# A change to a kernel

A Trainium2 kernel in raw Bass. Each change is traced through the code before it is run; then its result is given, and at the end why.

## The inputs

From the reference program:

~~~python
D_MODEL = 1024
BATCH = 1
SEQ = 256
DEPTH = 1
EPS = 1e-6
NEG_INF = -1e30
FORCE_BONUS = 1e4
NSA_HEADS = 8
NSA_KV_GROUPS = 2
NSA_HPG = NSA_HEADS // NSA_KV_GROUPS
NSA_HEAD_DIM = 64
CMP_BLOCK = 32
CMP_STRIDE = 16
CMP_HIDDEN = 128
SEL_BLOCK = 64
SEL_TOPK = 16
N_LOCAL_FORCED = 2
WINDOW = 512
SEL_Q_CHUNK = 64
Q_BLOCK = 128
MLA_HEADS = 8
MLA_Q_LORA = 256
MLA_KV_LORA = 128
MLA_NOPE_DIM = 64
MLA_ROPE_DIM = 32
MLA_V_DIM = 64
ROPE_THETA = 10000.0
PEER_HEADS = 8
PEER_N_KEYS = 128
PEER_N_EXPERTS = PEER_N_KEYS * PEER_N_KEYS
PEER_QUERY_DIM = 256
PEER_TOPK = 16
PEER_TOKEN_CHUNK = 256
NSA_Q_W = NSA_HEADS * NSA_HEAD_DIM
NSA_KV_W = NSA_KV_GROUPS * NSA_HEAD_DIM
NSA_GATE_W = 3 * NSA_HEADS
MLA_OUT_W = MLA_HEADS * MLA_V_DIM
IN_SPLITS = (NSA_Q_W, NSA_KV_W, NSA_KV_W, NSA_KV_W, NSA_KV_W, NSA_KV_W, NSA_KV_W, NSA_GATE_W,
             MLA_Q_LORA, MLA_KV_LORA, MLA_ROPE_DIM, D_MODEL, D_MODEL)
IN_WIDTH = sum(IN_SPLITS)
~~~

The reference program's inputs, by name, type and shape:

~~~text
x: float32 [1, 256, 1024]
positions: int32 [1, 256]
norm1_g: float32 [1, 1024]
w_in: float32 [1, 1024, 3768]
nsa_cmp_pos_k: float32 [1, 32, 64]
nsa_cmp_w1_k: float32 [1, 2048, 128]
nsa_cmp_w2_k: float32 [1, 128, 64]
nsa_cmp_pos_v: float32 [1, 32, 64]
nsa_cmp_w1_v: float32 [1, 2048, 128]
nsa_cmp_w2_v: float32 [1, 128, 64]
mla_q_norm_g: float32 [1, 256]
mla_kv_norm_g: float32 [1, 128]
mla_w_uq: float32 [1, 256, 768]
mla_w_ukv: float32 [1, 128, 1024]
w_branch_nsa: float32 [1, 512, 1024]
w_branch_mla: float32 [1, 512, 1024]
w_out: float32 [1, 1024, 1024]
norm2_g: float32 [1, 1024]
peer_w_query: float32 [1, 1024, 2048]
peer_sub_keys_1: float32 [1, 128, 128]
peer_sub_keys_2: float32 [1, 128, 128]
peer_expert_down: float32 [1, 16384, 1024]
peer_expert_up: float32 [1, 16384, 1024]
norm_f_g: float32 [1024]
~~~

## The kernel

This version passes the check below. Parts that the changes do not touch are left out, as marked.

~~~python
from contextlib import ExitStack
import numpy as np
import concourse.bass as bass
from concourse import mybir
F32 = mybir.dt.float32
U32 = mybir.dt.uint32
I32 = mybir.dt.int32
ALU = mybir.AluOpType
ACT = mybir.ActivationFunctionType
AXX = mybir.AxisListType.X
P = 128
DM = 1024
TOK = 256
NT = TOK // P
KC = DM // P
HD = 64
NH = 8
NCMP = TOK // 16
ROPE = 32
QKW = HD + ROPE
NK = 128
TOP = 16
EPS = 1e-6
NEG = -1e30
LOWEST = -3e38
GELU_C = 0.044715
# ... lines 27 to 35 stand in the diff
    512, 640, 768, 896, 1024, 1152, 1280, 1304, 1720)
MLA_W = 416
CHUNKS = [(C_CQ, MLA_W), (C_KCMP, 512), (C_KWIN, 280), (0, 512)] + [(C_GN + 512 * c, 512) for c in range(4)]
CHUNK_UNITS = (2, 7, 10, 14, 16, 18, 20, 22)
class Steps:
    def __init__(self, eng, sem):
        self.eng, self.sem, self.n, self.turn = eng, sem, 0, 0
    def link(self, ins):
        ins.then_inc(self.sem, 1)
        self.n += 1
        self.eng.wait_ge(self.sem, self.turn + self.n)
    def mark(self, ins):
        ins.then_inc(self.sem, 1)
        self.n += 1
    def wait(self):
        self.eng.wait_ge(self.sem, self.turn + self.n)
def bc(ap, dims):
    return bass.AP(ap.tensor, ap.offset, [list(ap.ap[0])] + [list(d) for d in dims])
def block_program(nc, a, out):
    ctx = ExitStack()
    with ctx:
        def sb(name, words, dt=F32):
            return ctx.enter_context(nc.sbuf_tensor(name, [P, words], dt))
        def sem(name):
            return ctx.enter_context(nc.semaphore(name))
        region_q = sb("region_q", 16384)
        region_w = sb("region_w", 16384)
        x_sb = sb("x_sb", 2048)
        gates = sb("gates", 4096)
        xT = sb("xT", 2048)
        oT = sb("oT", 2048)
        g2b = sb("g2b", 1024)
        pool_bd = sb("pool_bd", 6400)
        ident = sb("ident", 128)
        skT = sb("skT", 256)
        g1c = sb("g1c", 8)
        gmc = sb("gmc", 3)
# ... lines 73 to 79 stand in the diff
            if len(dims) == 2:
                return v.rearrange("p (a b) -> p a b", a=dims[0])
            if len(dims) == 3:
# ... lines 83 to 85 left out
        gt = view(gates, 0, 2, 2048)
        xTv = view(xT, 0, 8, 256)
        gfb = view(xT, 0, 1024)
        oTv = view(oT, 0, 8, 256)
# ... lines 90 to 107 left out
        wq = view(region_q, 0, KC, 2048)
# ... lines 109 to 132 left out
        ring_dn = view(region_w, 0, RING, 1024)
        ring_up = view(region_w, 8192, RING, 1024)
        at[0] = 0
        def in_b(*dims):
            v = view(pool_bd, at[0], *dims)
            at[0] += int(np.prod(dims))
            return v
# ... lines 140 to 144 left out
        vml = in_b(2, 512)
        peT = in_b(3, 256)
        VBD = in_b(512)
        nsag = sb("nsag", 48)
        kcT = sb("kcT", 32)
        biasC = sb("biasC", 256)
        maskC = sb("maskC", 32)
        blkmask = sb("blkmask", 8)
        PTc = sb("PTc", 256)
        coef = sb("coef", 64)
        sums = sb("sums", 56)
# ... lines 156 to 163 stand in the diff
        cand = in_b(256)
        scrap2 = in_b(256)
        hot = in_b(512)
        ts_v = in_b(TOP)
        ab_f = in_b(2, TOP)
        r12 = in_b(2, TOP)
        soft = [in_b(TOP) for _ in range(2)]
# ... lines 171 to 185 stand in the diff
        win_q_in = sem("win_q_in")
        g1_in = sem("g1_in")
        vec_in, mla_w_in, cmp_w_in, g2_in, sk_sem, pos_in = (sem(n) for n in (
            "vec_in", "mla_w_in", "cmp_w_in", "g2_in", "sk_sem", "pos_in"))
        wbn_in, wbm_in, wo_in, wq_in, gf_in = (sem(n) for n in ("wbn_in", "wbm_in", "wo_in", "wq_in", "gf_in"))
# ... lines 191 to 193 left out
        rstd1, rstd_mla, rstd2, rstd3 = (sem(n) for n in ("rstd1", "rstd_mla", "rstd2", "rstd3"))
# ... lines 195 to 212 left out
        ot_mm, ot_cp = sem("ot_mm"), sem("ot_cp")
        y_mm, y_used, merged = sem("y_mm"), sem("y_used"), sem("merged")
        mg_mm, mg_cp, wo_mm, h_ready = sem("mg_mm"), sem("mg_cp"), sem("wo_mm"), sem("h_ready")
# ... lines 216 to 230 stand in the diff
        def heads(kind, j):
            return (2 * j, 2 * j + 1) if kind == "mla" else (j, 4 + j)
        GATE_MM = 4 * NT * KC
# ... lines 234 to 236 left out
        def gate_tanh(act, v):
            c, t = v // 2, v % 2
            act.wait_ge(a_mm, 14 + v + 1)
            act.activation(gt[:, t, 512 * c:512 * (c + 1)], banks[6 + v % 2][:, :], ACT.Tanh, scale=0.5).then_inc(a_cp, 1)
# ... lines 241 to 253 stand in the diff
            return gt[:, t, DM + half * 512:DM + (half + 1) * 512]
        cols = [slice(half * 512, (half + 1) * 512) for half in range(2)]
        block = ctx.enter_context(nc.Block())
        @block.sync
        def _(sp):
# ... lines 259 to 270 left out
            for t in range(2):
                sp.dma_start(xs[:, t, :], a["x"][tok_rows[t], :]).then_inc(x_in[t], 16)
# ... lines 273 to 276 left out
            for k in range(2):
                sp.dma_start(w_uqn[:, k, :].rearrange("p (h c) -> p h c", h=NH), uq[:, k, :, 0:HD]).then_inc(mla_w_in, 16)
                sp.dma_start(w_uqp[:, k, :].rearrange("p (h c) -> p h c", h=NH), uq[:, k, :, HD:QKW]).then_inc(mla_w_in, 16)
            sp.dma_start(w_uk.rearrange("p (h c) -> p h c", h=NH), ukv[:, :, 0:HD]).then_inc(mla_w_in, 16)
            sp.dma_start(w_uv.rearrange("p (h c) -> p h c", h=NH), ukv[:, :, HD:2 * HD]).then_inc(mla_w_in, 16)
# ... lines 282 to 315 left out
        def _(pool):
# ... lines 317 to 336 left out
            for t in range(2):
                cols = maskM[:, t * P:t * P + (t + 1) * P]
# ... lines 339 to 344 left out
            for h in range(NH - 1, -1, -1):
                own.link(pool.tensor_scalar(out=biasN[:, h, :], in0=biasN[:, 0, :], scalar1=-(2.0 ** -(h + 1)), scalar2=None, op0=ALU.mult))
                for t in range(2):
                    cols = biasN[:, h, t * P:t * P + (t + 1) * P]
# ... lines 349 to 355 left out
            for t in range(2):
                cols = maskC[:, t * 16:(t + 1) * 16]
# ... lines 358 to 361 left out
                for h in range(NH - 1, -1, -1):
                    cols = biasC[:, t * P + h * 16:t * P + (h + 1) * 16]
                    own.link(pool.tensor_scalar(out=cols, in0=biasC[:, t * P:t * P + 16], scalar1=-(2.0 ** -(h + 1)), scalar2=None, op0=ALU.mult))
                    own.link(pool.affine_select(out=cols, in_=cols, compare_op=ALU.is_ge, fill=NEG, base=t * P - 31,
# ... lines 366 to 371 left out
            pool.engine_nop().then_inc(mask_ready, 1)
            def rstd_h(t):
                pool.wait_ge(ssq2, 2 * t + 2)
                own.link(pool.tensor_tensor(out=stat[:, 16 + t:17 + t], in0=stat[:, 32 + 2 * t:33 + 2 * t],
# ... lines 376 to 449 stand in the diff
        @block.scalar
        def _(act):
            own = Steps(act, own_act)
            def copy(out_, in_, scale=1.0):
                return act.activation(out_, in_, ACT.Copy, scale=scale)
            act.wait_ge(x_in[1], 16)
            act.activation(gt[:, 1, DM:2 * DM], xs[:, 1, :], ACT.Square, accum_out=stat[:, 1:2]).then_inc(ssq[1], 1)
# ... lines 457 to 472 left out
            for t in range(2):
                act.activation(rope[:, t, 0:8, :], mla_tok[:, t, 0:256].rearrange("p (a b) -> p a b", a=8), ACT.Square,
                               accum_out=stat[:, 4 + 2 * t:5 + 2 * t]).then_inc(ssq_mla, 1)
                act.activation(rope[:, t, 8:12, :], mla_tok[:, t, 256:384].rearrange("p (a b) -> p a b", a=4), ACT.Square,
                               accum_out=stat[:, 5 + 2 * t:6 + 2 * t]).then_inc(ssq_mla, 1)
# ... lines 478 to 483 left out
            for t in range(2):
                a_unit(8 + t, val[1][:, t, :], P)
                act.activation(nsag[:, t * 24:(t + 1) * 24], banks[6 + (8 + t) % 2][:, P:P + 24], ACT.Tanh, scale=0.5).then_inc(a_cp, 1)
# ... lines 487 to 489 left out
            copy(skT[:, :], banks[3][:, 0:256]).then_inc(sk_cp, 1)
# ... lines 491 to 508 left out
            copy(kcT[:, :], banks[2][:, 0:32]).then_inc(kc_cp, 1)
            for t in range(2):
                act.wait_ge(sc_max, t + 1)
                act.activation(Sc[:, t * P:(t + 1) * P], Sc[:, t * P:(t + 1) * P], ACT.Exp).then_inc(sc_exp, 1)
            gate_tanh(act, 1)
            done = 2
            for n, (kind, t, j) in enumerate(UNITS):
# ... lines 516 to 518 left out
                K = (t + 1) * P
                for e, h in enumerate(heads(kind, j)):
                    at_sum = (n // 4) * 8 + h
                    act.activation(P_sb[n % 2][:, e, 0:K], S_sb[n % 2][:, e, 0:K], ACT.Exp,
                                   bias=mxs[:, 4 * (n % 2) + 2 + e:4 * (n % 2) + 3 + e],
                                   accum_out=sums[:, at_sum:at_sum + 1]).then_inc(p_ready, 1)
# ... lines 525 to 530 left out
            for b in range(4):
                act.wait_ge(ot_mm, b + 1)
                t, part = b % 2, b // 2
                copy(oTv[:, 4 * part:4 * part + 4, tok_rows[t]], banks[b][:, :].rearrange("p (a b) -> p a b", a=4)).then_inc(ot_cp, 1)
            def mergedT_copy(t):
                for half in range(2):
                    act.wait_ge(mg_mm, 2 * t + half + 1)
                    copy(xTv[:, 4 * half:4 * half + 4, tok_rows[t]],
                         banks[mg_bank(t, half)][:, :].rearrange("p (a b) -> p a b", a=4)).then_inc(mg_cp, 1)
            def square_h(t):
                for half in range(2):
                    act.wait_ge(h_ready, 2 * t + half + 1)
                    at_sum = 32 + 2 * t + half
                    act.activation(normed(t, half), xs[:, t, cols[half]], ACT.Square, accum_out=stat[:, at_sum:at_sum + 1]).then_inc(ssq2, 1)
            def normedT_copy(t):
                for half in range(2):
# ... lines 547 to 615 stand in the diff
                               accum_out=stat[:, 28 + half:29 + half]).then_inc(ssq3, 1)
        @block.vector
        def _(dve):
# ... lines 619 to 621 left out
            dve.tensor_tensor_reduce(out=gt[:, 0, DM:2 * DM], in0=xs[:, 0, :], in1=xs[:, 0, :], scale=1.0, scalar=0.0,
                                     op0=ALU.mult, op1=ALU.add, accum_out=stat[:, 0:1]).then_inc(ssq[0], 1)
            for t in range(2):
                dve.wait_ge(rstd1, t + 1)
                dve.tensor_scalar(out=gt[:, t, 0:DM], in0=xs[:, t, :], scalar1=stat[:, 2 + t:3 + t], scalar2=None, op0=ALU.mult).then_inc(xn_ready, 1)
            dve.wait_ge(g1_in, 16)
            for n in range(4):
                t, half = n // 2, n % 2
                dve.wait_ge(xt_mm, n + 1)
                dve.tensor_tensor(out=xTv[:, 4 * half:4 * half + 4, tok_rows[t]],
                                  in0=banks[2 + n % 2][:, :].rearrange("p (a b) -> p a b", a=4),
                                  in1=bc(g1c[:, 4 * half:4 * half + 1], [[1, 4], [0, P]]), op=ALU.mult).then_inc(xt_cp, 1)
# ... lines 634 to 756 left out
            for n in range(N + 3):
# ... lines 758 to 764 left out
                if n < N:
                    kind, t, j = UNITS[n]
                    K = (t + 1) * P
# ... lines 768 to 770 left out
                    for e, h in enumerate(heads(kind, j)):
                        bias = maskM[:, t * P:t * P + K] if kind == "mla" else biasN[:, h, t * P:t * P + K]
                        m = 4 * (n % 2) + e
                        dve.tensor_tensor_reduce(out=S_sb[n % 2][:, e, 0:K], in0=banks[n % 2][:, e * K:(e + 1) * K], in1=bias,
                                                 scale=1.0, scalar=LOWEST, op0=ALU.add, op1=ALU.max, accum_out=mxs[:, m:m + 1]).then_inc(own_dve, 1)
# ... lines 776 to 784 left out
            def gated(t, n):
                dve.wait_ge(y_mm, 4 * t + n + 1)
                part = gt[:, t, n * 512:(n + 1) * 512]
                dve.tensor_tensor(out=part, in0=part, in1=banks[y_bank(t, n)][:, :], op=ALU.mult).then_inc(y_used, 1)
            def merge(t, half):
                dve.wait_ge(y_used, 4 * t + half + 3)
                part = gt[:, t, cols[half]]
                dve.tensor_tensor(out=part, in0=part, in1=normed(t, half), op=ALU.add).then_inc(merged, 1)
            def residual(t):
                for half in range(2):
                    dve.wait_ge(wo_mm, 2 * t + half + 1)
                    part = xs[:, t, cols[half]]
                    dve.tensor_tensor(out=part, in0=part, in1=banks[wo_bank(t, half)][:, :], op=ALU.add).then_inc(h_ready, 1)
            def norm2(t):
                dve.wait_ge(rstd2, t + 1)
                for half in range(2):
                    dve.scalar_tensor_tensor(out=normed(t, half), in0=xs[:, t, cols[half]], scalar=stat[:, 18 + t:19 + t],
                                             in1=g2b[:, cols[half]], op0=ALU.mult, op1=ALU.mult).then_inc(xt2_ready, 1)
            for n in range(3):
                gated(0, n)
            merge(0, 0)
            gated(0, 3)
            merge(0, 1)
            dve.wait_ge(g2_in, 16)
            residual(0)
# ... lines 810 to 916 stand in the diff
                own.n += 2
                dve.wait_ge(own_dve, own.n)
            def add_row(k, at=slice(0, DM)):
                return dve.scalar_tensor_tensor(out=xs[:, 1, at], in0=ring_up[:, k % RING, at], scalar=cof[1][:, k:k + 1],
                                                in1=xs[:, 1, at], op0=ALU.mult, op1=ALU.add)
# ... lines 922 to 931 stand in the diff
                link(add_row(k))
            add_y(1)
            k = ADDED[-1]
            dve.wait_ge(up_in[k % RING], (2 * LAST + 1 + k // RING) * 16)
            for half in range(2):
                add_row(k, cols[half]).then_inc(hy_ready, 1)
            dve.wait_ge(rstd3, 2)
            for half in range(2):
                norm_f(1, cols[half])
        @block.tensor
        def _(pe):
            idn = ident[:, :]
            def mm(out_, lhsT, rhs, start=True, stop=True):
                return pe.matmul(out_, lhsT, rhs, start=start, stop=stop)
            own = Steps(pe, own_pe)
            def tr(out_, in_):
                return pe.transpose(out_, in_, idn)
# ... lines 949 to 974 left out
            def arrived(c):
# ... lines 976 to 1084 left out
            def scores(n):
                kind, t, j = UNITS[n]
                K = (t + 1) * P
# ... lines 1088 to 1180 left out
            def w_out(t):
                pe.wait_ge(mg_cp, 2 * t + 2)
                for half in range(2):
                    for k in range(KC):
                        last = mm(banks[wo_bank(t, half)][:, :], xTv[:, k, tok_rows[t]], wo[:, k, half * 512:(half + 1) * 512], k == 0, k == KC - 1)
                    last.then_inc(wo_mm, 1)
            def normedT(t):
                for half in range(2):
                    pe.wait_ge(xt2_ready, 2 * t + half + 1)
                    for k in range(4):
# ... lines 1191 to 1234 stand in the diff
            branch(0, 0)
            pe.wait_ge(pt_cp, N)
            outputT(3)
# ... lines 1238 to 1240 left out
            pe.wait_ge(wo_in, 16)
            w_out(0)
            branch(1, 0)
# ... lines 1244 to 1289 stand in the diff
          "wb_mla": "w_branch_mla", "w_out": "w_out", "norm2_g": "norm2_g", "w_query": "peer_w_query",
          "sub_keys_1": "peer_sub_keys_1", "sub_keys_2": "peer_sub_keys_2", "expert_down": "peer_expert_down",
          "expert_up": "peer_expert_up", "norm_f_g": "norm_f_g", "x": "x", "positions": "positions"}
def kernel(**inputs):
    import concourse.bacc as bacc
    from concourse.bass_utils import run_bass_kernel_spmd as run
# ... lines 1296 to 1307 left out
~~~

## The check

Each version is built for the chip and then run in the instruction-level simulator with its race detector on. The run must end, and the outputs must be finite and agree with the reference within bounds. A version can fail by a data race, a semaphore race, a deadlock, NaN or inf, wrong values, a read of memory that it has not written, or a refusal by the build. The simulator fills memory that was never written with NaN and refuses most reads of bytes that still belong to an earlier tile.

## Change 1, to the kernel above

~~~diff
--- before.py
+++ after.py
@@ -27,9 +27,11 @@
 GELU_S = float(np.sqrt(2.0 / np.pi))
 RING = 8
 SLOTS = TOP
-DVE_LINKS = 46
-LOOPS = NH - 1
-LAST = 2 * LOOPS + 1
+STEPS = 2 * NH
+LAST = STEPS - 1
+DIAGS = SLOTS
+LAG = 5
+PICKS = 4
 ADDED = (9, 11, 14, 15)
 WEIGHED = [k for k in range(SLOTS) if k not in ADDED]
 C_KCMP, C_VCMP, C_KSEL, C_VSEL, C_KWIN, C_VWIN, C_GATE, C_CQ, C_GN = (
@@ -73,7 +75,10 @@
         stat = sb("stat", 64)
         io16 = sb("io16", 16)
         o_mla1 = sb("o_mla1", 512)
-        banks = [ctx.enter_context(nc.psum_tensor(f"bank{i}", [P, 512], F32)) for i in range(8)]
+        banks = [ctx.enter_context(nc.psum_tensor(f"bank{i}", [P, 512], F32)) for i in range(4)]
+        xn_ps = ctx.enter_context(nc.psum_tensor("xn_ps", [P, DM], F32))
+        banks += [xn_ps[:, 0:512], xn_ps[:, 512:DM]]
+        banks += [ctx.enter_context(nc.psum_tensor(f"bank{i}", [P, 512], F32)) for i in (6, 7)]
         def view(t, at, *dims):
             n = int(np.prod(dims))
             v = t[:, at:at + n]
@@ -156,8 +161,8 @@
         mxs = sb("mxs", 8)
         assert at[0] <= 6400, at[0]
         at[0] = 0
-        q_tok = [in_b(256) for _ in range(2)]
-        q_T = [in_b(256) for _ in range(2)]
+        q_tok = in_b(256)
+        q_T = in_b(256)
         top_v = in_b(2, TOP)
         top_if = in_b(2, TOP)
         scrap = in_b(256)
@@ -171,15 +176,13 @@
         hdn = in_b(TOP)
         gel = in_b(3, TOP)
         cof = [in_b(TOP) for _ in range(2)]
-        diag = in_b(RING, P)
+        diag = in_b(DIAGS, P)
         d_stat = in_b(16)
         assert at[0] <= 6400
         top_i = sb("top_i", 32, U32)
         pos_i = sb("pos_i", 16, U32)
         ab_i = sb("ab_i", 32, U32)
-        chosen = [sb(f"chosen{t}", TOP, U32) for t in range(2)]
-        idx_dn = [sb(f"idx_dn{t}", TOP, U32) for t in range(2)]
-        idx_up = [sb(f"idx_up{t}", TOP, U32) for t in range(2)]
+        chosen = [sb(f"chosen{b}", TOP, U32) for b in range(PICKS)]
         pos_i32 = sb("pos_i32", 2, I32)
         x_in = [sem(f"x_in{t}") for t in range(2)]
         win_in = [sem(f"win_in{b}") for b in range(2)]
@@ -216,15 +219,13 @@
         ssq2, xt2_ready, xt2_mm, xt2_cp = sem("ssq2"), sem("xt2_ready"), sem("xt2_mm"), sem("xt2_cp")
         q_mm, q_cp, qt_mm, qt_cp, key_mm = (sem(n) for n in ("q_mm", "q_cp", "qt_mm", "qt_cp", "key_mm"))
         keys_read, top_ready, exp_ready, soft_ready = (sem(n) for n in ("keys_read", "top_ready", "exp_ready", "soft_ready"))
-        chosen_ready, chosen_taken = sem("chosen_ready"), sem("chosen_taken")
+        chosen_ready = sem("chosen_ready")
         dn_in = [sem(f"dn_in{r}") for r in range(RING)]
         up_in = [sem(f"up_in{r}") for r in range(RING)]
         dn_used, up_used = sem("dn_used"), sem("up_used")
         poly_ready, tanh_ready, cof_ready, diag_ready = (sem(n) for n in ("poly_ready", "tanh_ready", "cof_ready", "diag_ready"))
-        y_zero, y_started, y_done = sem("y_zero"), sem("y_started"), sem("y_done")
+        xn_in = sem("xn_in")
         hy_ready, ssq3, out_ready, out_sem = sem("hy_ready"), sem("ssq3"), sem("out_ready"), sem("out_sem")
-        pass_pool = sem("pass_pool")
-        pass_dve = sem("pass_dve")
         own_pe = sem("own_pe")
         own_dve, own_act, own_pool = sem("own_dve"), sem("own_act"), sem("own_pool")
         UNITS = [(kind, t, j) for kind in ("sel", "win", "mla") for t in range(2) for j in range(4)]
@@ -241,13 +242,17 @@
         def view_trig_in(v):
             return v[:, 3:5, :].rearrange("p c (t f) -> p c t f", t=2)
         def mg_bank(t, half):
-            return ((4, 5), (7, 2))[t][half]
+            return ((4, 5), (0, 1))[t][half]
         def xt2_bank(t, half):
-            return ((4, 5), (7, 6))[t][half]
+            return ((4, 5), (2, 3))[t][half]
         def wo_bank(t, half):
-            return 2 * (1 - t) + half
+            return 2 + half
         def y_bank(t, n):
-            return ((4, 6, 7, 5), (0, 1, 7, 3))[t][n]
+            return ((4, 6, 7, 5), (0, 1, 2, 3))[t][n]
+        def tile_of(s):
+            return s // NH
+        def expert_bank(s, half):
+            return 2 * tile_of(s) + half
         w_in = a["w_in"]
         tok_rows = [slice(t * P, (t + 1) * P) for t in range(2)]
         def normed(t, half):
@@ -376,74 +381,37 @@
                                             in1=stat[:, 33 + 2 * t:34 + 2 * t], op=ALU.add))
                 rstd(stat[:, 18 + t:19 + t], stat[:, 16 + t:17 + t], DM).then_inc(rstd2, 1)
             rstd_h(0)
-            def take(t, s):
-                pool.wait_ge(chosen_ready, s + 1)
-                pool.sem_inc(pass_pool, 1)
-                pool.tensor_copy(idx_dn[t][:, :], chosen[t][:, :]).then_inc(chosen_taken, 1)
-                pool.wait_ge(chosen_taken, s + 1)
-                pool.sem_inc(pass_pool, 1)
-            def keep(t):
-                own.link(pool.tensor_copy(idx_up[t][:, :], idx_dn[t][:, :]))
-                pool.sem_inc(pass_pool, 1)
-            def gather(ring, arrived, used, table, idx, k, s, first):
-                if not (first and k < RING):
-                    pool.wait_ge(used, s * SLOTS + k - RING + 1)
-                    pool.sem_inc(pass_pool, 1)
+            def gather(ring, arrived, table, k, s):
                 pool.indirect_dma_start(
                     out=ring[:, k % RING, :], out_offset=None, in_=table,
-                    in_offset=bass.IndirectOffsetOnAxis(ap=idx[:, k:k + 1], axis=0)).then_inc(arrived[k % RING], 16)
-            def down(t, k, s, first=False):
-                gather(ring_dn, dn_in, dn_used, a["expert_down"], idx_dn[t], k, s, first)
-            def up(t, k, s, first=False):
-                gather(ring_up, up_in, up_used, a["expert_up"], idx_up[t], k, s, first)
-            take(0, 0)
+                    in_offset=bass.IndirectOffsetOnAxis(ap=chosen[s % PICKS][:, k:k + 1], axis=0)).then_inc(arrived[k % RING], 16)
+            def down(n):
+                s, k = n // SLOTS, n % SLOTS
+                if k == 0:
+                    pool.wait_ge(chosen_ready, s + 1)
+                if n >= RING:
+                    pool.wait_ge(dn_used, n - RING + 1)
+                gather(ring_dn, dn_in, a["expert_down"], k, s)
+            def up(n):
+                s, k = n // SLOTS, n % SLOTS
+                if n >= RING:
+                    pool.wait_ge(up_used, n - RING + 1)
+                gather(ring_up, up_in, a["expert_up"], k, s)
             pool.wait_ge(y_mm, 6)
-            for k in range(SLOTS):
-                if k == RING // 2:
+            for n in range(SLOTS + LAG):
+                if n == RING // 2:
                     pool.wait_ge(y_mm, 8)
-                down(0, k, 0, first=True)
-            rstd_h(1)
+                down(n)
             pool.wait_ge(wo_mm, 4)
-            keep(0)
-            for k in range(SLOTS):
-                up(0, k, 0, first=True)
-            take(1, 1)
-            for k in range(SLOTS):
-                down(1, k, 1)
-            keep(1)
-            for k in range(RING):
-                up(1, k, 1)
-            take(0, 2)
-            for k in range(SLOTS):
-                down(0, k, 2)
-                if k >= SLOTS - RING:
-                    up(1, k, 1)
-            n0 = own.n
-            with pool.Fori(1, LOOPS) as i:
-                own.turn = (i - 1) * 2
-                own.n = n0
-                keep(0)
-                take(1, 2 * i + 1)
-                for k in range(SLOTS):
-                    down(1, k, 2 * i + 1)
-                    up(0, k, 2 * i)
-                keep(1)
-                take(0, 2 * i + 2)
-                for k in range(SLOTS):
-                    down(0, k, 2 * i + 2)
-                    up(1, k, 2 * i + 1)
-            own.turn, own.n = 0, n0 + 2 * (LOOPS - 1)
-            keep(0)
-            take(1, LAST)
-            for k in range(SLOTS):
-                down(1, k, LAST)
-                up(0, k, LAST - 1)
-            keep(1)
-            for k in range(SLOTS):
-                if k == 10:
+            for n in range(STEPS * SLOTS):
+                if n == SLOTS:
+                    rstd_h(1)
+                if n == 10 * SLOTS:
                     pool.wait_ge(ssq3, 1)
                     rstd(stat[:, 26:27], stat[:, 24:25], DM).then_inc(rstd3, 1)
-                up(1, k, LAST)
+                up(n)
+                if n + SLOTS + LAG < STEPS * SLOTS:
+                    down(n + SLOTS + LAG)
             pool.wait_ge(ssq3, 3)
             own.link(pool.tensor_tensor(out=stat[:, 25:26], in0=stat[:, 28:29], in1=stat[:, 29:30], op=ALU.add))
             rstd(stat[:, 27:28], stat[:, 25:26], DM).then_inc(rstd3, 1)
@@ -547,69 +515,67 @@
                     act.wait_ge(xt2_mm, 2 * t + half + 1)
                     copy(oTv[:, 4 * half:4 * half + 4, tok_rows[t]],
                          banks[xt2_bank(t, half)][:, :].rearrange("p (a b) -> p a b", a=4)).then_inc(xt2_cp, 1)
-            def query_copy(t, p):
+            def fill_xn(t):
+                for half in range(2):
+                    if t == 0:
+                        act.wait_ge(xt2_cp, 2)
+                    else:
+                        act.wait_ge(dn_used, NH * SLOTS)
+                    copy(xn_ps[:, cols[half]], normed(t, half)).then_inc(xn_in, 1)
+            def query_copy(p):
                 act.wait_ge(q_mm, p + 1)
-                copy(q_tok[t], banks[4][:, t * 256:(t + 1) * 256]).then_inc(q_cp, 1)
-            def queryT_copy(t, p):
+                copy(q_tok, banks[6][:, 0:256]).then_inc(q_cp, 1)
+            def queryT_copy(p):
                 act.wait_ge(qt_mm, p + 1)
-                copy(q_T[t], banks[5][:, t * 256:(t + 1) * 256]).then_inc(qt_cp, 1)
-            def softmax_exp(t, p):
+                copy(q_T, banks[6][:, 256:512]).then_inc(qt_cp, 1)
+            def softmax_exp(p):
                 act.wait_ge(top_ready, p + 1)
-                act.activation(soft[t], ts_v, ACT.Exp, bias=d_stat[:, 0:1], accum_out=d_stat[:, 1:2]).then_inc(exp_ready, 1)
+                act.activation(soft[p % 2], ts_v, ACT.Exp, bias=d_stat[:, 0:1], accum_out=d_stat[:, 1:2]).then_inc(exp_ready, 1)
             def gelu_tanh(s):
                 act.wait_ge(poly_ready, s + 1)
                 act.activation(gel[:, 1, :], gel[:, 0, :], ACT.Tanh, scale=GELU_S).then_inc(tanh_ready, 1)
-            def diagonal(t, k, s, first=False):
+            def diagonal(k, s):
                 if k == 0:
                     act.wait_ge(cof_ready, s + 1)
-                if not (first and k < RING):
-                    act.wait_ge(up_used, s * SLOTS + k - RING + 1)
-                act.activation(diag[:, k % RING, :], ident[:, :], ACT.Copy, scale=cof[t][:, k:k + 1]).then_inc(diag_ready, 1)
-            def half_step(t_up, s, prepare):
-                if prepare:
-                    query_copy(t_up, s + 2)
-                for k in range(SLOTS):
-                    if k == 4 and prepare:
-                        queryT_copy(t_up, s + 2)
-                    if k == 12 and prepare:
-                        softmax_exp(t_up, s + 2)
-                    diagonal(t_up, k, s)
-                gelu_tanh(s + 1)
+                if s > 0:
+                    act.wait_ge(up_used, (s - 1) * SLOTS + k + 1)
+                act.activation(diag[:, k, :], ident[:, :], ACT.Copy, scale=cof[s % 2][:, k:k + 1]).then_inc(diag_ready, 1)
             mergedT_copy(0)
             square_h(0)
             normedT_copy(0)
-            query_copy(0, 0)
-            queryT_copy(0, 0)
-            softmax_exp(0, 0)
+            query_copy(0)
+            queryT_copy(0)
+            fill_xn(0)
+            query_copy(1)
+            queryT_copy(1)
+            softmax_exp(0)
             mergedT_copy(1)
-            square_h(1)
-            normedT_copy(1)
+            softmax_exp(1)
+            query_copy(2)
+            queryT_copy(2)
             gelu_tanh(0)
-            act.wait_ge(y_started, 1)
-            for k in range(RING):
-                diagonal(0, k, 0, first=True)
-            query_copy(1, 1)
-            queryT_copy(1, 1)
-            for k in range(RING, SLOTS):
-                if k == 8:
-                    softmax_exp(1, 1)
-                if k == 10:
-                    query_copy(0, 2)
-                if k == 11:
-                    queryT_copy(0, 2)
-                diagonal(0, k, 0, first=True)
-            softmax_exp(0, 2)
-            gelu_tanh(1)
-            half_step(1, 1, True)
-            with act.Fori(1, LOOPS) as i:
-                half_step(0, 2 * i, True)
-                half_step(1, 2 * i + 1, True)
-            half_step(0, LAST - 1, False)
-            for k in WEIGHED:
-                if k == RING:
+            for s in range(LAST):
+                for k in range(SLOTS):
+                    diagonal(k, s)
+                if s == 0:
+                    query_copy(3)
+                    queryT_copy(3)
+                    square_h(1)
+                if s == 2:
+                    normedT_copy(1)
+                if s == NH + 1:
                     act.wait_ge(hy_ready, 1)
                     act.activation(gt[:, 0, 0:DM], xs[:, 0, :], ACT.Square, accum_out=stat[:, 24:25]).then_inc(ssq3, 1)
-                diagonal(1, k, LAST)
+                if s + 2 < STEPS:
+                    softmax_exp(s + 2)
+                if s + 4 < STEPS:
+                    query_copy(s + 4)
+                    queryT_copy(s + 4)
+                gelu_tanh(s + 1)
+                if s + 1 == NH - 1:
+                    fill_xn(1)
+            for k in WEIGHED:
+                diagonal(k, LAST)
             for half in range(2):
                 act.wait_ge(hy_ready, half + 2)
                 act.activation(gt[:, 1, cols[half]], xs[:, 1, cols[half]], ACT.Square,
@@ -810,107 +776,87 @@
             norm2(0)
             gated(1, 0)
             def top16(*searches):
-                def then(make):
-                    for search in searches:
-                        own.mark(make(*search))
-                    ready()
-                def ready():
-                    own.wait()
-                    dve.sem_inc(pass_dve, 1)
-                then(lambda values, index, src, scratch: dve.max(values[:, 0:8], src))
+                for values, index, src, scratch in searches:
+                    own.mark(dve.max(values[:, 0:8], src))
+                yield
+                own.wait()
                 for values, index, src, scratch in searches:
                     own.mark(dve.match_replace(scratch, values[:, 0:8], src, LOWEST))
                 for values, index, src, scratch in searches:
-                    dve.max_index(index[:, 0:8], values[:, 0:8], src)
-                ready()
-                then(lambda values, index, src, scratch: dve.max(values[:, 8:16], scratch))
-                then(lambda values, index, src, scratch: dve.max_index(index[:, 8:16], values[:, 8:16], scratch))
-            def choose(t, p):
+                    own.mark(dve.max_index(index[:, 0:8], values[:, 0:8], src))
+                yield
+                own.wait()
+                for values, index, src, scratch in searches:
+                    own.mark(dve.max(values[:, 8:16], scratch))
+                yield
+                own.wait()
+                for values, index, src, scratch in searches:
+                    own.mark(dve.max_index(index[:, 8:16], values[:, 8:16], scratch))
+                yield
+            def choose(p):
+                at_key = (p % 2) * 256
                 dve.wait_ge(key_mm, p + 1)
-                dve.sem_inc(pass_dve, 1)
-                top16(*[(top_v[:, half, :], top_i[:, half * TOP:(half + 1) * TOP],
-                         banks[6][:, t * 256 + half * NK:t * 256 + (half + 1) * NK], scrap[:, half * NK:(half + 1) * NK])
-                        for half in range(2)])
+                yield from top16(*[(top_v[:, half, :], top_i[:, half * TOP:(half + 1) * TOP],
+                                    banks[7][:, at_key + half * NK:at_key + (half + 1) * NK], scrap[:, half * NK:(half + 1) * NK])
+                                   for half in range(2)])
+                own.wait()
                 dve.tensor_copy(top_if.rearrange("p a b -> p (a b)"), top_i[:, :]).then_inc(keys_read, 1)
-                link(dve.tensor_tensor(out=cand.rearrange("p (a b) -> p a b", a=TOP), in0=bc(top_v[:, 0, 0:1], [[1, TOP], [0, TOP]]),
-                                       in1=bc(top_v[:, 1, 0:1], [[0, TOP], [1, TOP]]), op=ALU.add))
-                dve.sem_inc(pass_dve, 1)
-                top16((ts_v, pos_i, cand, scrap2))
+                own.mark(dve.tensor_tensor(out=cand.rearrange("p (a b) -> p a b", a=TOP), in0=bc(top_v[:, 0, 0:1], [[1, TOP], [0, TOP]]),
+                                           in1=bc(top_v[:, 1, 0:1], [[0, TOP], [1, TOP]]), op=ALU.add))
+                yield
+                own.wait()
+                if p > 0:
+                    dve.wait_ge(exp_ready, p)
+                yield from top16((ts_v, pos_i, cand, scrap2))
+                own.wait()
                 dve.tensor_scalar(out=d_stat[:, 0:1], in0=ts_v[:, 0:1], scalar1=-1.0, scalar2=None, op0=ALU.mult).then_inc(top_ready, 1)
-                dve.tensor_scalar(out=ab_i[:, 0:TOP], in0=pos_i[:, :], scalar1=4, scalar2=None, op0=ALU.logical_shift_right)
-                link(dve.tensor_scalar(out=ab_i[:, TOP:2 * TOP], in0=pos_i[:, :], scalar1=15, scalar2=None, op0=ALU.bitwise_and))
-                link(dve.tensor_copy(ab_f.rearrange("p a b -> p (a b)"), ab_i[:, :]))
-                link(dve.tensor_tensor(out=hot.rearrange("p (h a b) -> p h a b", h=2, a=TOP), in0=bc(ab_f[:, 0, 0:1], [[TOP, 2], [1, TOP], [0, TOP]]),
-                                       in1=bc(io16[:, 0:1], [[0, 2], [0, TOP], [1, TOP]]), op=ALU.is_equal))
-                link(dve.tensor_tensor(out=hot.rearrange("p (h a b) -> p h a b", h=2, a=TOP), in0=hot.rearrange("p (h a b) -> p h a b", h=2, a=TOP),
-                                       in1=bc(top_if[:, 0, 0:1], [[TOP, 2], [0, TOP], [1, TOP]]), op=ALU.mult))
-                link(dve.tensor_reduce(out=r12.rearrange("p h a -> p (h a)"), in_=hot.rearrange("p (q b) -> p q b", b=TOP), axis=AXX, op=ALU.add))
-            def give(t, p, first=False):
-                if not first:
-                    dve.wait_ge(chosen_taken, p - 1)
-                dve.scalar_tensor_tensor(out=chosen[t][:, :], in0=r12[:, 0, :], scalar=float(NK), in1=r12[:, 1, :],
+                own.mark(dve.tensor_scalar(out=ab_i[:, 0:TOP], in0=pos_i[:, :], scalar1=4, scalar2=None, op0=ALU.logical_shift_right))
+                own.mark(dve.tensor_scalar(out=ab_i[:, TOP:2 * TOP], in0=pos_i[:, :], scalar1=15, scalar2=None, op0=ALU.bitwise_and))
+                yield
+                own.wait()
+                own.mark(dve.tensor_copy(ab_f.rearrange("p a b -> p (a b)"), ab_i[:, :]))
+                yield
+                own.wait()
+                hot4 = hot.rearrange("p (h a b) -> p h a b", h=2, a=TOP)
+                own.mark(dve.tensor_tensor(out=hot4, in0=bc(ab_f[:, 0, 0:1], [[TOP, 2], [1, TOP], [0, TOP]]),
+                                           in1=bc(io16[:, 0:1], [[0, 2], [0, TOP], [1, TOP]]), op=ALU.is_equal))
+                yield
+                own.wait()
+                dve.wait_ge(keys_read, p + 1)
+                own.mark(dve.tensor_tensor(out=hot4, in0=hot4, in1=bc(top_if[:, 0, 0:1], [[TOP, 2], [0, TOP], [1, TOP]]), op=ALU.mult))
+                yield
+                own.wait()
+                own.mark(dve.tensor_reduce(out=r12.rearrange("p h a -> p (h a)"), in_=hot.rearrange("p (q b) -> p q b", b=TOP), axis=AXX, op=ALU.add))
+                yield
+                own.wait()
+                if p >= PICKS:
+                    dve.wait_ge(up_used, (p - PICKS + 1) * SLOTS)
+                dve.scalar_tensor_tensor(out=chosen[p % PICKS][:, :], in0=r12[:, 0, :], scalar=float(NK), in1=r12[:, 1, :],
                                          op0=ALU.mult, op1=ALU.add).then_inc(chosen_ready, 1)
-            def softmax(t, p):
+                yield
+            CHOOSE_TURNS = 15
+            AHEAD = 7
+            def softmax(p):
                 dve.wait_ge(exp_ready, p + 1)
                 link(dve.reciprocal(d_stat[:, 2:3], d_stat[:, 1:2]))
-                link(dve.tensor_scalar(out=soft[t], in0=soft[t], scalar1=d_stat[:, 2:3], scalar2=0.5, op0=ALU.mult, op1=ALU.mult))
-            def dot(t, k, s):
+                link(dve.tensor_scalar(out=soft[p % 2], in0=soft[p % 2], scalar1=d_stat[:, 2:3], scalar2=0.5, op0=ALU.mult, op1=ALU.mult))
+            def dot(k, s):
                 dve.wait_ge(dn_in[k % RING], (2 * s + k // RING + 1) * 16)
                 row = ring_dn[:, k % RING, :]
-                dve.tensor_tensor_reduce(out=row, in0=row, in1=gt[:, t, DM:2 * DM], scale=1.0, scalar=0.0,
+                dve.tensor_tensor_reduce(out=row, in0=xn_ps[:, :], in1=row, scale=1.0, scalar=0.0,
                                          op0=ALU.mult, op1=ALU.add, accum_out=hdn[:, k:k + 1]).then_inc(dn_used, 1)
-            def coefficients(t, s, first=False):
+            def coefficients(s):
                 dve.wait_ge(dn_used, (s + 1) * SLOTS)
                 link(dve.tensor_tensor(out=gel[:, 0, :], in0=hdn, in1=hdn, op=ALU.mult))
                 link(dve.tensor_scalar(out=gel[:, 0, :], in0=gel[:, 0, :], scalar1=GELU_C, scalar2=1.0, op0=ALU.mult, op1=ALU.add))
                 dve.tensor_tensor(out=gel[:, 0, :], in0=gel[:, 0, :], in1=hdn, op=ALU.mult).then_inc(poly_ready, 1)
                 dve.wait_ge(tanh_ready, s + 1)
                 link(dve.scalar_tensor_tensor(out=gel[:, 2, :], in0=gel[:, 1, :], scalar=1.0, in1=hdn, op0=ALU.add, op1=ALU.mult))
-                if not first:
+                if s >= 2:
                     dve.wait_ge(diag_ready, (s - 1) * SLOTS)
-                dve.tensor_tensor(out=cof[t], in0=gel[:, 2, :], in1=soft[t], op=ALU.mult).then_inc(cof_ready, 1)
-            def half_step(t_dot, s, prepare, first=False):
-                for k in range(SLOTS):
-                    dot(t_dot, k, s)
-                    if k == RING - 1 and prepare:
-                        choose(1 - t_dot, s + 1)
-                        give(1 - t_dot, s + 1)
-                coefficients(t_dot, s, first)
-                if prepare:
-                    softmax(1 - t_dot, s + 1)
-            choose(0, 0)
-            give(0, 0, first=True)
-            softmax(0, 0)
-            for n in range(1, 4):
-                gated(1, n)
-            for half in range(2):
-                merge(1, half)
-            dve.memset(diag[:, :, :], 0.0).then_inc(y_zero, 1)
-            for k in range(SLOTS):
-                if k == 10:
-                    residual(1)
-                if k == 12:
-                    norm2(1)
-                dot(0, k, 0)
-            coefficients(0, 0, first=True)
-            choose(1, 1)
-            give(1, 1, first=True)
-            softmax(1, 1)
-            half_step(1, 1, True, first=True)
-            half_step(0, 2, True)
-            n0 = own.n
-            per = None
-            with dve.Fori(1, LOOPS) as i:
-                own.turn = (i - 1) * DVE_LINKS
-                half_step(1, 2 * i + 1, True)
-                half_step(0, 2 * i + 2, True)
-            per = own.n - n0
-            assert per == DVE_LINKS, per
-            own.turn, own.n = 0, n0 + DVE_LINKS * (LOOPS - 1)
-            half_step(1, LAST, False)
-            dve.wait_ge(gf_in, 16)
+                dve.tensor_tensor(out=cof[s % 2], in0=gel[:, 2, :], in1=soft[s % 2], op=ALU.mult).then_inc(cof_ready, 1)
             def add_y(t):
-                dve.wait_ge(y_done, t + 1)
+                dve.wait_ge(up_used, (NH * SLOTS, LAST * SLOTS + len(WEIGHED))[t])
                 for half in range(2):
                     part = xs[:, t, half * 512:(half + 1) * 512]
                     dve.tensor_tensor(out=part, in0=part, in1=banks[2 * t + half][:, :], op=ALU.add).then_inc(own_dve, 1)
@@ -922,10 +868,43 @@
             def norm_f(t, at=slice(0, DM)):
                 dve.scalar_tensor_tensor(out=xs[:, t, at], in0=xs[:, t, at], scalar=stat[:, 26 + t:27 + t], in1=gfb[:, at],
                                          op0=ALU.mult, op1=ALU.mult).then_inc(out_ready, 1)
-            add_y(0)
-            dve.engine_nop().then_inc(hy_ready, 1)
-            dve.wait_ge(rstd3, 1)
-            norm_f(0)
+            for _ in choose(0):
+                pass
+            softmax(0)
+            for n in range(1, 4):
+                gated(1, n)
+            for half in range(2):
+                merge(1, half)
+            picking = None
+            for s in range(STEPS):
+                if tile_of(s) != tile_of(s - 1) or s == 0:
+                    dve.wait_ge(xn_in, 2 * tile_of(s) + 2)
+                if s < 2:
+                    picking = choose(s + 1)
+                for k in range(SLOTS):
+                    dot(k, s)
+                    if s >= 2 and k == SLOTS - AHEAD:
+                        picking = choose(s + 2) if s + 2 < STEPS else None
+                    if s == 1 and k == SLOTS - AHEAD:
+                        picking = choose(3)
+                    if picking is not None:
+                        next(picking, None)
+                        if s < 2 and k < CHOOSE_TURNS // 2 + 1:
+                            next(picking, None)
+                    if s == 2 and k == 8:
+                        norm2(1)
+                    if s == NH + 1 and k == 8:
+                        add_y(0)
+                        dve.engine_nop().then_inc(hy_ready, 1)
+                    if s == NH + 4 and k == 8:
+                        dve.wait_ge(gf_in, 16)
+                        dve.wait_ge(rstd3, 1)
+                        norm_f(0)
+                coefficients(s)
+                if s + 1 < STEPS:
+                    softmax(s + 1)
+                if s == 0:
+                    residual(1)
             dve.wait_ge(cof_ready, LAST + 1)
             for k in ADDED[:-1]:
                 dve.wait_ge(up_in[k % RING], (2 * LAST + 1 + k // RING) * 16)
@@ -1191,44 +1170,35 @@
                         last = tr(banks[xt2_bank(t, half)][:, k * P:(k + 1) * P],
                                   gt[:, t, DM + (4 * half + k) * P:DM + (4 * half + k + 1) * P])
                     last.then_inc(xt2_mm, 1)
-            def query(t, head, p, first=False):
-                if not first:
+            def query(p):
+                t, head = tile_of(p), p % NH
+                if p > 0:
                     pe.wait_ge(q_cp, p)
                 for k in range(KC):
-                    rhs = wq[:, k, bass.ds(head * 256, 256)]
-                    last = mm(banks[4][:, t * 256:(t + 1) * 256], oTv[:, k, tok_rows[t]], rhs, k == 0, k == KC - 1)
+                    last = mm(banks[6][:, 0:256], oTv[:, k, tok_rows[t]], wq[:, k, head * 256:(head + 1) * 256], k == 0, k == KC - 1)
                 last.then_inc(q_mm, 1)
-            def queryT(t, p, first=False):
+            def queryT(p):
                 pe.wait_ge(q_cp, p + 1)
-                if not first:
+                if p > 0:
                     pe.wait_ge(qt_cp, p)
                 for half in range(2):
-                    last = tr(banks[5][:, t * 256 + half * P:t * 256 + (half + 1) * P], q_tok[t][:, half * P:(half + 1) * P])
+                    last = tr(banks[6][:, 256 + half * P:256 + (half + 1) * P], q_tok[:, half * P:(half + 1) * P])
                 last.then_inc(qt_mm, 1)
-            def key_scores(t, p, first=False):
+            def key_scores(p):
                 pe.wait_ge(qt_cp, p + 1)
-                if not first:
-                    pe.wait_ge(keys_read, p)
-                for half in range(2):
-                    last = mm(banks[6][:, t * 256 + half * P:t * 256 + (half + 1) * P], q_T[t][:, half * P:(half + 1) * P],
-                              skT[:, half * P:(half + 1) * P])
+                if p >= 2:
+                    pe.wait_ge(keys_read, p - 1)
+                for half in range(2):
+                    at_ = (p % 2) * 256 + half * P
+                    last = mm(banks[7][:, at_:at_ + P], q_T[:, half * P:(half + 1) * P], skT[:, half * P:(half + 1) * P])
                 last.then_inc(key_mm, 1)
-            def weigh(t, k, s, stop=False, nth=None):
+            def weigh(k, s, start=False, stop=False, nth=None):
                 pe.wait_ge(diag_ready, s * SLOTS + (k if nth is None else nth) + 1)
                 pe.wait_ge(up_in[k % RING], (2 * s + k // RING + 1) * 16)
                 for half in range(2):
-                    last = mm(banks[2 * t + half][:, :], diag[:, k % RING, :], ring_up[:, k % RING, half * 512:(half + 1) * 512],
-                              False, stop)
+                    last = mm(banks[expert_bank(s, half)][:, :], diag[:, k, :], ring_up[:, k % RING, half * 512:(half + 1) * 512],
+                              start, stop)
                 last.then_inc(up_used, 1)
-            def half_step(t, s, head, prepare, stop=False):
-                if prepare:
-                    query(t, head, s + 2)
-                for k in range(SLOTS):
-                    if k == 4 and prepare:
-                        queryT(t, s + 2)
-                    if k == 8 and prepare:
-                        key_scores(t, s + 2)
-                    weigh(t, k, s, stop and k == SLOTS - 1)
             pe.wait_ge(wbn_in, 16)
             pe.wait_ge(wbm_in, 16)
             pe.wait_ge(a_cp, 22)
@@ -1244,46 +1214,44 @@
             normedT(0)
             pe.wait_ge(xt2_cp, 2)
             pe.wait_ge(wq_in, 16)
-            query(0, 0, 0, first=True)
-            queryT(0, 0, first=True)
-            key_scores(0, 0, first=True)
+            query(0)
+            queryT(0)
+            key_scores(0)
+            pe.wait_ge(h_ready, 2)
             for n in range(1, 4):
                 branch(1, n)
+            query(1)
+            queryT(1)
+            key_scores(1)
             mergedT(1)
             pe.wait_ge(y_used, 8)
             w_out(1)
-            pe.wait_ge(y_zero, 1)
-            pe.wait_ge(h_ready, 4)
-            for b in range(4):
-                last = mm(banks[b][:, :], diag[:, 0, :], diag[:, 0:4, :], True, False)
-            last.then_inc(y_started, 1)
-            pe.wait_ge(keys_read, 1)
-            normedT(1)
-            pe.wait_ge(xt2_cp, 4)
-            query(1, 0, 1)
-            weigh(0, 0, 0)
-            queryT(1, 1)
-            weigh(0, 1, 0)
-            key_scores(1, 1)
-            for k in range(2, SLOTS):
-                if k == 8:
-                    query(0, 1, 2)
-                if k == 9:
-                    queryT(0, 2)
-                if k == 10:
-                    key_scores(0, 2)
-                weigh(0, k, 0)
-            half_step(1, 1, 1, True)
-            with pe.Fori(1, LOOPS) as i:
-                half_step(0, 2 * i, i + 1, True)
-                half_step(1, 2 * i + 1, i + 1, True)
-            half_step(0, LAST - 1, 0, False, stop=True)
-            pe.wait_ge(up_used, LAST * SLOTS)
-            pe.sem_inc(y_done, 1)
+            query(2)
+            queryT(2)
+            key_scores(2)
+            pe.wait_ge(mg_cp, 4)
+            for s in range(LAST):
+                for k in range(SLOTS):
+                    weigh(k, s, start=k == 0 and s % NH == 0, stop=k == SLOTS - 1 and s % NH == NH - 1)
+                    if s == 0 and k == 1:
+                        query(3)
+                    if s == 0 and k == 2:
+                        queryT(3)
+                    if s == 0 and k == 3:
+                        key_scores(3)
+                    if s == 2 and k == 0:
+                        normedT(1)
+                    if s == NH - 4 and k == 2:
+                        pe.wait_ge(xt2_cp, 4)
+                    if s + 4 < STEPS:
+                        if k == 5:
+                            query(s + 4)
+                        if k == 6:
+                            queryT(s + 4)
+                        if k == 7:
+                            key_scores(s + 4)
             for nth, k in enumerate(WEIGHED):
-                weigh(1, k, LAST, stop=k == WEIGHED[-1], nth=nth)
-            pe.wait_ge(up_used, LAST * SLOTS + len(WEIGHED))
-            pe.sem_inc(y_done, 1)
+                weigh(k, LAST, stop=k == WEIGHED[-1], nth=nth)
 _NAMES = {"w_in": "w_in", "norm1_g": "norm1_g", "pos_k": "nsa_cmp_pos_k", "w1k": "nsa_cmp_w1_k", "w2k": "nsa_cmp_w2_k",
           "pos_v": "nsa_cmp_pos_v", "w1v": "nsa_cmp_w1_v", "w2v": "nsa_cmp_w2_v", "mla_q_norm_g": "mla_q_norm_g",
           "mla_kv_norm_g": "mla_kv_norm_g", "w_uq": "mla_w_uq", "w_ukv": "mla_w_ukv", "wb_nsa": "w_branch_nsa",
~~~

### Trace

1. Hunks in order.
 - Constants: `STEPS = 16`, `LAST = 15`, `DIAGS = 16`, `LAG = 5`, `PICKS = 4`.
 - PSUM: banks 4 and 5 become halves of `xn_ps`.
 - `pool_bd`: single `q_tok` and `q_T`, `diag` of 16 slots; outside it, four `chosen` tiles in place of two `chosen` and `idx_dn`/`idx_up`.
 - Semaphores: `chosen_taken`, `y_zero`, `y_started`, `y_done` and `pass_*` go; `xn_in` comes.
 - `mg_bank`, `xt2_bank`, `wo_bank` and `y_bank` are remapped; `expert_bank` is new.
 - Pool: an unrolled gather stream, downs 21 ahead of ups.
 - ACT: `fill_xn`, one query pipeline, unrolled diagonals.
 - DVE: `choose` becomes a generator run between dots; `dot` reads `xn_ps`.
 - PE: queries in bank 6, key scores in halves of bank 7, `weigh` with a start flag.

2. Space in `pool_bd`: 256+256+32+32+256+256+256+512+16+32+32+32+16+48+32+2048+16 = 4128 words of 6400. It closes. PSUM is 4 + 2 + 2 banks = 8.

3. Is the new operand of `dot` legal? `in0=xn_ps[:, :]` is PSUM and `in1=row` is SBUF. The Trainium skill allows one PSUM tensor input per VectorE instruction. `copy(xn_ps[:, cols[half]], normed(t, half))` writes fp32 into PSUM, also allowed.

4. Who fills `xn_ps`, and when? `fill_xn(0)` waits `xt2_cp >= 2`, so the transposes in banks 4 and 5 have been copied out, and no later PE work for tile 1 uses those banks: `mg_bank(1)` is (0, 1), `xt2_bank(1)` is (2, 3). DVE waits `xn_in >= 2` at s=0 and 4 at s=8. `fill_xn(1)` waits `dn_used >= 128`, all tile 0 dots. It follows `gelu_tanh(7)` at ACT s=6, so DVE reaches its wait for 4 without a cycle. `normed(1)` was written by `norm2(1)` in DVE step 2, seen by ACT through `xt2_ready`, PE and `xt2_mm`. Closed.

5. Accumulators. Tile 0 takes banks 0 and 1, started at s=0, after `y_used >= 8` and `mg_cp >= 4`. Tile 1 takes banks 2 and 3, started at s=8, after `xt2_cp >= 4` at s=4, k=2. `residual(1)` has read banks 2 and 3 before `norm2(1)` raises `xt2_ready`, which gates `normedT(1)`. The zero memset is replaced by `start=k == 0 and s % NH == 0`, first in each bank. Closed.

6. Rings and indices. `down(n)` waits `dn_used >= n-7`; `up(n)` waits `up_used >= n-7`. `up(255)` needs 248 = 240 + 8, reached at weighed k=7, and its slot 7 held k=7. `chosen[p % 4]` is rewritten after `up_used >= (p-3)*16`, so step p-4 has been weighed completely. `diag` slot k is rewritten after `up_used >= (s-1)*16+k+1`. `cof[s % 2]` waits `diag_ready >= (s-1)*16`. All close.

7. Can the start deadlock? DVE `softmax(0)` needs `exp_ready` 1. ACT reaches `softmax_exp(0)` after `queryT_copy(1)`, which needs PE past `branch(1, 3)`. The body of `branch` is left out; its tile 1 banks 0 to 3 need no `gated(1, ...)` to free one another, and `h_ready >= 2` precedes `choose(0)`. ACT then needs `top_ready` 2 from `choose(1)`, run in DVE step 0 by double `next` calls: 15 yields, 16 calls by k=7. Downs 0 to 20 do not wait for ups. No cycle appears.

8. Steady state. PE `queryT(s+4)` at k=6 needs ACT past `softmax_exp(s+2)`, hence the tenth turn of `choose(s+2)`, at DVE step s+1, k=2. That dot is n=16s+18, whose gather follows `up(16s-3)`, needing `up_used` 16s-10. Closed. Pool's `rstd_h(1)` at n=16 needs `residual(1)` after DVE step 0, whose gathers are already issued. At n=160 the wait for `ssq3` 1 depends on `add_y(0)` at step 9, n=152, while downs to 180 are issued. Closed. `add_y(1)` waits 240+12 = 252, the last `weigh`.

9. Softmax state. `choose(p)` waits `exp_ready >= p` before rewriting `ts_v`. `softmax_exp(s+2)` overwrites `soft[s % 2]` after `cof_ready >= s+1`, which ended its reader. `own.mark`/`own.wait` count every `own_dve` increment. Closed.

10. Bank 6: can PE write it while ACT reads it? `query(p)` waits `q_cp >= p`, and the preceding `key_scores(p-1)` waited `qt_cp >= p`; `queryT(p)` waits `q_cp >= p+1`. Both halves are idle each time. Closed.

11. Bank 7 gets the same question. `key_scores(p)` writes `banks[7][:, at_:at_ + P]` with `at_ = (p % 2) * 256 + half * P`, after `if p >= 2: pe.wait_ge(keys_read, p - 1)`. `keys_read = p-1` means `choose(0)` to `choose(p-2)` have finished reading. `choose(p-1)` reads the other half of the same bank on DVE. The earlier code waited `keys_read >= p`, which excluded this.

12. Does another chain order the pair? For p=1 there is no `keys_read` wait at all: `key_scores(1)` needs `qt_cp` 2, and ACT reaches `queryT_copy(1)` without anything from `choose(0)`'s reads. For a middle s, `key_scores(s+4)` at (s, 7) follows ACT `softmax_exp(s+2)`, which covers `choose(s+2)` only. `choose(s+3)` reads bank 7 in DVE step s+1 at k=9 to 12. In the other direction, dot n=16s+25 needs `down(16s+25)`, issued after `up(16s+4)`, needing `up_used` only 16s-3; it does not show PE past (s, 7). Neither direction is ordered.

13. How near in time? Pool issues `up(16s+7)` next to `down(16s+28)`, that is weigh k=7 beside dot k=12 of step s+1, within the reading turns. The Trainium skill says a TensorE write and a VectorE read of one bank and quadrant at once collide even on disjoint columns. Column halves do not separate them; both use all 128 partitions.

14. Weighing. Values, space, ring order and progress close on the printed lines. The open fault is the unordered PE write and DVE read in bank 7, from p=1 on. Disjoint bytes mean only bank-level checking, or a real overlap, reports it, so some doubt remains. The forecast is a PSUM bank conflict between `key_scores(p)` and `choose(p-1)`.

Verdict before the run: it fails with a data race (chance of passing: 42 in 100).

### Result

The version failed with a data race.

~~~text
PsumBankConflict: PSUM bank conflict (core 0): PE WRITE(bank7) and the earlier DVE READ(bank7) both use PSUM bank 7, partitions 0-31, and nothing orders them: the earlier instruction is DVE instruction #265 and engine PE is only synchronized with DVE instructions through #258.
Prior Instruction I-3755 : DVE MaxIndex out=[dt.uint32@top_i_set+16:[[32, 128], [1, 8]]] in=[dt.float32@pool_bd_set+528:[[6400, 128], [1, 8]], dt.float32@bank7_set+128:[[512, 128], [1, 128]]]  update:S[own_dve]++1
Current Instruction I-6075 :  PE Matmult wait:S[qt_cp]>=2 out=[dt.float32@bank7_set+256:[[512, 128], [1, 128]]] in=[dt.float32@skT_set:[[256, 128], [1, 128]], dt.float32@pool_bd_set+256:[[6400, 128], [1, 128]]] start_tensor_calc=True stop_tensor_calc=True tile_size=(128, 128) tile_position=(0, 0) 
~~~

## Trying a fix

Steps 11 and 12 found this. PE Matmult I-6075, waiting only `qt_cp` 2, is `key_scores(1)`; DVE MaxIndex I-3755, #265, is `choose(0)`, ordered only through #258. The new `keys_read` threshold lags by one pick; `key_scores(p)` must wait `keys_read >= p`, whichever half it writes.

~~~diff
--- before.py
+++ after.py
@@ -1187,6 +1187,6 @@
             def key_scores(p):
                 pe.wait_ge(qt_cp, p + 1)
-                if p >= 2:
-                    pe.wait_ge(keys_read, p - 1)
+                if p > 0:
+                    pe.wait_ge(keys_read, p)
                 for half in range(2):
                     at_ = (p % 2) * 256 + half * P
~~~

`keys_read` p follows every bank 7 read of `choose(p-1)`, so the pair is ordered. The risk is a cycle: `key_scores(s+4)` now waits for DVE step s+1, k=13, dot 16s+29. Its gather follows `up(16s+8)`, needing `up_used` 16s+1, while PE has 16s+8. At the start, counts 1, 2 and 3 come from `choose(0)`, step 0 k=2 and step 1 k=2, which those PE waits do not block. A second hidden race remains possible. Chance of passing: 85 in 100.

The patched version passed the check.

The run confirms that waiting for `keys_read` p orders `key_scores(p)` after the bank 7 reads of `choose(p-1)`, and that the new waits close no cycle; the patched version was not run on a chip. It cures the fault and keeps the two halves. It gives up the overlap between the write of one half and the reads of the other: in steady state PE may not pass k=7 before DVE's turn at k=13 of the next step. No other place needs mending.

## Why change 1 failed

What decides is bank and partitions, not bytes: the Trainium skill's PSUM page says that TensorE and VectorE may not use one bank and quadrant at once, even at different addresses. Before the change, every `key_scores` after the first waited `keys_read` >= p. On a chip, harm comes only when the two overlap in time: the skill describes an error status and wrong reads. That overlap was not run.

The trace in hindsight. Steps 11 and 12 decided it: the relaxed `keys_read` count, and for p=1 "no `keys_read` wait at all".

Step 12 is false in "reads bank 7 in DVE step s+1 at k=9 to 12". Only the `max` at k=9 and the `match_replace` and `max_index` at k=10 take `src`; the turns at k=11 and 12 read `scratch`, which is `scrap` in SBUF. Step 13 is therefore false in "dot k=12 of step s+1, within the reading turns"; the missing order stands without it.

Step 7 rested on the left-out body of `branch`. Step 14 doubted whether disjoint bytes would be reported; the message settles that they are. Its "from p=1 on" is false for p=2: ACT runs `queryT_copy(2)` after `softmax_exp(1)`, which waits `top_ready` >= 2, raised by `choose(1)` after its bank 7 reads, so `key_scores(2)` is ordered behind them; p=1, and p=3 onward, are not. The patched version makes the order explicit for every p above 0.

To carry over. When a change double-buffers a PSUM result in two column halves of one bank and loosens the wait by one turn, check that the TensorE write is still ordered, before or after, against the VectorE reads of the other half on the same partitions, because the conflict goes by bank and quadrant, not by bytes.
